# A change to a kernel

A Trainium2 kernel in raw Bass. Each change is traced through the code before it is run; then its result is given, and at the end why.

## The inputs

From the reference program:

~~~python
D_MODEL = 1024
BATCH = 1
SEQ = 128
DEPTH = 2
DEC_BATCH = 1
DEC_SEQ = 512
PAST_LEN = 128
GRID_W = 64
HEAD_DIM = 64
N_RET_HEADS = 8
N_NA_HEADS = 8
RET_WIDTH = N_RET_HEADS * HEAD_DIM
NA_WIDTH = N_NA_HEADS * HEAD_DIM
MIX_WIDTH = RET_WIDTH + NA_WIDTH
IN_WIDTH = 4 * RET_WIDTH + 3 * NA_WIDTH
D_FF = 2816
CONV_W = 3
CHUNK = 128
NA_KH_MAX = 8
NA_KW = 16
NA_QB = 16
NA_KB = 2 * NA_KW
ATTN_QBLOCK = 128
ROPE_BASE = 10000.0
EPS = 1e-6
NEG_INF = -1e9
kernel_name = "hymba_retention_natten_prefix_dit"
_drawn_inputs = setup_inputs
def setup_inputs(seed: int = 0) -> dict:
    key = jax.random.key(seed)
    ks = jax.random.split(key, 24)
    f32 = jnp.float32
    def nrm(k, shape, scale):
        return scale * jax.random.normal(k, shape, f32)
    decay_base = jnp.log(jnp.power(2.0, 5.0 + jnp.arange(N_RET_HEADS, dtype=f32)) - 1.0)
    return {
        'x_prompt': nrm(ks[0], (BATCH, SEQ, D_MODEL), 1.0),
        'x_sample': nrm(ks[1], (DEC_BATCH, DEC_SEQ, D_MODEL), 1.0),
        'c': nrm(ks[2], (DEC_BATCH, D_MODEL), 1.0),
        'cache_na_k': nrm(ks[3], (DEC_BATCH, DEPTH, PAST_LEN, N_NA_HEADS, HEAD_DIM), 1.0),
        'cache_na_v': nrm(ks[4], (DEC_BATCH, DEPTH, PAST_LEN, N_NA_HEADS, HEAD_DIM), 1.0),
        'state_ret_fwd': nrm(ks[5], (DEC_BATCH, DEPTH, N_RET_HEADS, HEAD_DIM, HEAD_DIM), 0.5),
        'state_ret_bwd': nrm(ks[6], (DEC_BATCH, DEPTH, N_RET_HEADS, HEAD_DIM, HEAD_DIM), 0.5),
        'c_ctx': nrm(ks[7], (D_MODEL,), 1.0),
        'ada_w': nrm(ks[8], (DEPTH, D_MODEL, 6 * D_MODEL), 0.5 * D_MODEL ** -0.5),
        'ada_b': nrm(ks[9], (DEPTH, 6 * D_MODEL), 0.02),
        'g_pre_mix': 1.0 + nrm(ks[10], (DEPTH, D_MODEL), 0.05),
        'g_post_mix': 1.0 + nrm(ks[11], (DEPTH, D_MODEL), 0.05),
        'g_pre_ffn': 1.0 + nrm(ks[12], (DEPTH, D_MODEL), 0.05),
        'g_post_ffn': 1.0 + nrm(ks[13], (DEPTH, D_MODEL), 0.05),
        'w_in': nrm(ks[14], (DEPTH, D_MODEL, IN_WIDTH), D_MODEL ** -0.5),
        'ret_decay_fwd': decay_base + nrm(ks[15], (DEPTH, N_RET_HEADS), 0.1),
        'ret_decay_bwd': decay_base + nrm(ks[16], (DEPTH, N_RET_HEADS), 0.1),
        'na_rpb': nrm(ks[17], (DEPTH, N_NA_HEADS, 2 * NA_KH_MAX - 1, 2 * NA_KW - 1), 0.5),
        'w_out': nrm(ks[18], (DEPTH, MIX_WIDTH, D_MODEL), MIX_WIDTH ** -0.5),
        'w_up': nrm(ks[19], (DEPTH, D_MODEL, 2 * D_FF), D_MODEL ** -0.5),
        'conv_w': nrm(ks[20], (DEPTH, CONV_W, 2 * D_FF), CONV_W ** -0.5),
        'conv_b': nrm(ks[21], (DEPTH, 2 * D_FF), 0.02),
        'w_down': nrm(ks[22], (DEPTH, D_FF, D_MODEL), D_FF ** -0.5),
    }
def setup_inputs(seed=0):
    import zlib
    import numpy as np
    out = dict(_drawn_inputs(seed))
    spreads = {}
    factors = {'state_ret_fwd': 8.0, 'state_ret_bwd': 8.0, 'conv_b': 5.187}
    for name, (base, spread) in spreads.items():
        noise = np.random.default_rng([zlib.crc32(name.encode()), seed]).standard_normal(out[name].shape)
        drawn = base * np.exp(spread * noise) if base else spread * noise
        out[name] = jnp.asarray(drawn.astype(out[name].dtype))
    for name, factor in factors.items():
        out[name] = (out[name] * factor).astype(out[name].dtype)
    return out
~~~

## The kernel

This version passes the check below. Parts that the changes do not touch are left out, as marked.

~~~python
from contextlib import ExitStack
import numpy as np
import concourse.bass as bass
# ... lines 4 to 10 stand in the diff
P = 128
D = 1024
DEPTH = 2
CTX = 128
LAT = 512
TOK = CTX + LAT
NT = TOK // P
# ... lines 18 to 20 left out
DH = 64
H = 8
HP = H // 2
# ... lines 24 to 26 left out
W = 512
# ... lines 28 to 31 left out
BIG = 3.0e38
# ... lines 33 to 39 stand in the diff
G_IN = NB_IN * 4
# ... lines 41 to 83 left out
def build(nc, t):
    with ExitStack() as ctx:
        def sem(name):
            return ctx.enter_context(nc.semaphore(name))
        def sb(name, shape, dt=F32, stack=ctx):
            return stack.enter_context(nc.sbuf_tensor(name, shape, dt))
        x = sb("x", [P, NT, D])
        raw = sb("raw", [P, SLOTS, 1024])
        w_hi = sb("w_hi", [P, SLOTS, 1024], F32R)
# ... lines 93 to 100 stand in the diff
        ada_sq = sb("ada_sq", [P, D])
        par = sb("par", [P, NPAR])
        mod = sb("mod", [P, ADA, 2])
# ... lines 104 to 111 stand in the diff
        ctx_v = sb("ctx_v", [P, H, DH])
# ... lines 113 to 118 left out
        gn = sb("gn", [P, 4, NT, H])
# ... lines 120 to 127 left out
        with ExitStack() as s:
            y_ffn = sb("y_ffn", [P, NT, W], F32, s)
            zt_ffn = sb("zt_ffn", [P, D], F32, s)
        aT_lo = sb("aT_lo", [P, KD, TOK], F32R)
        with ExitStack() as s:
            qT = sb("qT", [P, HP, TOK], F32, s)
            with ExitStack() as s2:
                xc = sb("xc", [P, NT, W], F32, s2)
            with ExitStack() as s2:
                vn = sb("vn", [P, NT, W], F32, s2)
            kT = sb("kT", [P, HP, TOK], F32, s)
            vt = sb("vt", [P, NT, H, DH], F32, s)
            sg = sb("sg", [P, NT, W], F32, s)
            with ExitStack() as s2:
                xsq = sb("xsq", [P, NT, W], F32, s2)
# ... lines 143 to 161 stand in the diff
            diag = sb("diag", [P, NT, P], F32, s)
            tf = sb("tf", [P, 2, TOK], F32, s)
            y_mix = sb("y_mix", [P, NT, W], F32, s)
# ... lines 165 to 172 left out
        bank = [ctx.enter_context(nc.psum_tensor(f"bank{i}", [P, 512], F32)) for i in range(8)]
        CTX_BANK = (4, 7)
        PER, PRIME, LEAD = {}, {}, {}
        def counted(name, per, prime=0, lead=0):
            s_ = sem(name)
            PER[s_], PRIME[s_], LEAD[s_] = per, prime, lead
            return s_
# ... lines 180 to 188 left out
        par_in = counted("par_in", 16 * 6)
        bias_in = counted("bias_in", 16)
# ... lines 191 to 197 stand in the diff
        pre_std = counted("pre_std", 2 * NT)
# ... lines 199 to 206 left out
        rope_done = counted("rope_done", 2 * NT)
# ... lines 208 to 226 stand in the diff
        gn_step = counted("gn_step", 5 * NT)
        gn_sq = counted("gn_sq", NT)
        gn_std = counted("gn_std", NT)
        ret_done = counted("ret_done", NT)
        bias_done = counted("bias_done", NBIAS)
# ... lines 232 to 267 left out
        def at(s_, layer, n):
            return layer * PER[s_] + (n + PRIME[s_] + LEAD[s_])
# ... lines 270 to 279 left out
        halves = [(DH * (h % 2), h // 2) for h in range(H)]
# ... lines 281 to 284 left out
        qk_blocks = [0, 1, 5, 6]
# ... lines 286 to 292 stand in the diff
            sp_.dma_start(cond[:].rearrange("p c d -> p (c d)"), t["cond"].to_broadcast([P, 2 * D])).then_inc(cond_in, 16)
            sp_.wait_ge(primed, 1)
            def stream(layer, first, last):
                with sp_.Fori(first, last) as r:
# ... lines 297 to 307 left out
            with sp_.Fori(0, DEPTH) as layer:
                lay = bass.ds(layer, 1)
                for dst, src in [(par[:], t["par"][lay].rearrange("o p n -> p (o n)")),
# ... lines 311 to 314 left out
                                 (ctx_v[:, :, 0:DH], t["ctx_v"][lay].rearrange("o p h d -> (o p) h d"))]:
                    sp_.dma_start(dst, src).then_inc(par_in, 16)
                stream(layer, 0, BIAS_ROUND)
                sp_.dma_start(bias_raw[:], t["bias"][lay].rearrange("o p n -> p (o n)")).then_inc(bias_in, 16)
                sp_.wait_ge(st_done, at(st_done, layer, 1))
                sp_.dma_start(t["st"][lay].rearrange("o p n -> (o p) n"), stt[:]).then_inc(kv_out, 16)
                sp_.wait_ge(in_copied, at(in_copied, layer, 3 * NT))
                sp_.dma_start(t["nv"][lay].rearrange("o p n -> (o p) n"), vn[:, 0, :]).then_inc(kv_out, 16)
                sp_.dma_start(vt[:, 0, :, 0:DH], vn[:, 0, :].rearrange("p (h d) -> p h d", h=H)).then_inc(v_moved, 16)
                for r in range(ROWS):
                    tt, p0 = 1 + r // 2, GRID_W * (r % 2)
                    for jb in range(NQB):
                        sp_.dma_start(vt[CB * r:CB * (r + 1), 1 + jb, :, 0:DH],
# ... lines 328 to 330 left out
                sp_.wait_ge(in_copied, at(in_copied, layer, 4 * NT + 1))
                sp_.dma_start(t["nk"][lay].rearrange("o p n -> (o p) n"), tm[:, 0, :]).then_inc(kv_out, 16)
                stream(layer, BIAS_ROUND + 4, ROUNDS)
            for tt in range(NT):
                sp_.wait_ge(x_done, DEPTH * 2 * NT + NT + tt + 1)
                dst = t["yp"] if tt == 0 else t["ys"][(tt - 1) * P:tt * P, :]
# ... lines 337 to 348 stand in the diff
                        bias[:, :, e_, :].rearrange("p h (r c) -> p h r c", c=CB),
# ... lines 350 to 357 stand in the diff
            return w_used, at(w_used, layer, 4 * b + 4)
# ... lines 359 to 377 left out
        def blk(ap):
            return ap.rearrange("p (a q) -> p a q", a=4)
# ... lines 380 to 384 left out
        def _(act):
# ... lines 386 to 394 left out
            def pre_norm(w, layer):
                for tt in range(NT):
# ... lines 397 to 400 left out
                    act.activation(std[:, tt:tt + 1], ssq[:, 0, tt:tt + 1], ACT.Sqrt, bias=eps[:],
                                   scale=1.0 / D).then_inc(pre_std, 1)
# ... lines 403 to 405 left out
                for k in range(KD):
                    i = KD * w + k
                    act.wait_ge(norm_mod, at(norm_mod, layer, i + 1))
# ... lines 409 to 429 stand in the diff
                if b == 6:
                    act.wait_ge(v_moved, at(v_moved, layer, PER[v_moved]))
                    act.wait_ge(kv_out, at(kv_out, layer, 32))
                for tt in range(NT):
                    act.wait_ge(qk_tp, at(qk_tp, layer, NT * qk_blocks.index(b) + tt + 1))
# ... lines 435 to 449 left out
            def half_squares(w, n, layer):
                for tt in range(NT):
# ... lines 452 to 457 left out
                    if n == 1:
                        act.wait_ge(y_base, at(y_base, layer, w + 1))
                        act.activation(std[:, tt:tt + 1], ssq[:, 1, tt:tt + 1], ACT.Sqrt, bias=base[:, tt:tt + 1],
                                       scale=1.0 / D).then_inc(post_std, 1)
            with act.Fori(0, DEPTH) as the_layer:
                layer = stage(act, the_layer)
                pre_norm(0, layer)
                act.wait_ge(lg_step, at(lg_step, layer, LG_ABS))
                act.activation(lgt[:, 2, :], lgt[:, 1, :], ACT.Exp, scale=-1.0).then_inc(lg_exp, 1)
                for b in range(NB_IN):
                    layer = stage(act, the_layer)
                    if b - 1 in qk_blocks:
                        qk_evac(b - 1, layer)
# ... lines 471 to 482 stand in the diff
                        act.wait_ge(*tile_done(b, tt, layer))
                        src = bank[in_bank(b, tt)][:]
                        if b == 3:
                            act.activation(sg[:, tt, :], src, ACT.Silu).then_inc(in_copied, 1)
                            continue
                        if b == 2:
                            act.activation(vt[:, tt, :, 0:DH], src.rearrange("p (h d) -> p h d", h=H),
                                           ACT.Copy).then_inc(in_copied, 1)
                        else:
                            act.activation((vn if b == 4 else tm)[:, tt, :], src, ACT.Copy).then_inc(in_copied, 1)
# ... lines 493 to 507 stand in the diff
                            act.activation(xsq[:, tt, :], xc[:, tt, :], ACT.Square).then_inc(gn_sq, 1)
                        act.wait_ge(st_mm, at(st_mm, layer, 1))
                        act.activation(stt[:], bank[5][:], ACT.Copy).then_inc(st_done, 1)
                        for i in range(NT):
                            tt = (i + 1) % NT
                            act.wait_ge(gn_step, at(gn_step, layer, 2 * NT + i + 1))
                            act.activation(gn[:, 3, tt, :], gn[:, 2, tt, :], ACT.Sqrt, bias=eps[:],
                                           scale=1.0 / DH).then_inc(gn_std, 1)
                qk_evac(6, layer)
                layer = stage(act, the_layer)
                for tt in range(NT):
                    act.wait_ge(mix_tp, at(mix_tp, layer, tt + 1))
                    act.activation(aT_hi[:, 0:HP, tt * P:(tt + 1) * P], blk(bank[MIX_BANKS[tt]][:]),
                                   ACT.Copy).then_inc(mix_hi, 1)
# ... lines 522 to 591 left out
        def _(dve):
# ... lines 593 to 655 left out
            def decays(layer):
# ... lines 657 to 681 left out
                dve.scalar_tensor_tensor(T[3], T[3], 1.0, T[1], ALU.add, ALU.mult).then_inc(lg_step, 1)
                n += 1
                dve.tensor_scalar(T[2], lg_in, 0.0, None, ALU.min).then_inc(lg_step, 1)
                n += 1
                after()
                dve.scalar_tensor_tensor(lg[:].rearrange("p a h -> p (a h)"), T[3], -2.0, T[2], ALU.mult,
# ... lines 688 to 694 stand in the diff
                                    ).then_inc(lg_step, 1)
            def rotate(b, layer):
                for tt in range(NT):
                    ps_ = bank[in_bank(b, tt)]
                    dve.wait_ge(*tile_done(b, tt, layer))
# ... lines 700 to 707 stand in the diff
                    src = ps_[:].rearrange("p (h g e f) -> p h g e f", h=H, g=2, e=2)
                    swp = t1[:, 1, :].rearrange("p (h g e f) -> p h g e f", h=H, g=2, e=2)
                    sin = rope[:, 1, tt - 1, :].rearrange("p (g e f) -> p g e f", g=2, e=2)
                    if tt > 1:
                        dve.wait_ge(rope_done, at(rope_done, layer, NT * b + tt))
                    dve.tensor_tensor(t1[:, 0, :].rearrange("p (h d) -> p h d", h=H),
                                      ps_[:].rearrange("p (h d) -> p h d", h=H),
                                      rope[:, 0, tt - 1, :].unsqueeze(1).to_broadcast([P, H, DH]),
                                      ALU.mult).then_inc(rope_part, 1)
                    for e_ in range(2):
                        dve.tensor_tensor(swp[:, :, :, e_, :], src[:, :, :, 1 - e_, :],
                                          sin[:, :, e_, :].unsqueeze(1).to_broadcast([P, H, 2, 16]),
# ... lines 720 to 767 stand in the diff
                    dve.tensor_scalar(gn[:, 1, tt, :], gn[:, 0, tt, :], -1.0 / DH, None, ALU.mult).then_inc(gn_step, 1)
                    dve.wait_ge(gn_step, at(gn_step, layer, 2 * i + 2))
                    dve.tensor_tensor(xc[:, tt, :].rearrange("p (h d) -> p h d", h=H), o,
                                      gn[:, 1, tt, :].unsqueeze(2).to_broadcast([P, H, DH]),
                                      ALU.add).then_inc(gn_read, 1)
                for i in range(NT):
                    tt = (i + 1) % NT
                    dve.wait_ge(gn_sq, at(gn_sq, layer, i + 1))
                    dve.tensor_reduce(gn[:, 2, tt, :], xsq[:, tt, :].rearrange("p (h d) -> p h d", h=H), AX.X,
                                      ALU.add).then_inc(gn_step, 1)
                for i in range(NT):
                    tt = (i + 1) % NT
                    n = 3 * NT + 2 * i
                    dve.wait_ge(gn_std, at(gn_std, layer, i + 1))
                    dve.reciprocal(gn[:, 3, tt, :], gn[:, 3, tt, :]).then_inc(gn_step, 1)
                    dve.wait_ge(gn_step, at(gn_step, layer, n + 1))
                    x3 = xc[:, tt, :].rearrange("p (h d) -> p h d", h=H)
                    dve.tensor_tensor(x3, x3, gn[:, 3, tt, :].unsqueeze(2).to_broadcast([P, H, DH]),
                                      ALU.mult).then_inc(gn_step, 1)
                    dve.wait_ge(gn_step, at(gn_step, layer, n + 2))
                    dve.tensor_tensor(sg[:, tt, :], xc[:, tt, :], sg[:, tt, :], ALU.mult).then_inc(ret_done, 1)
            def post_norm(w, layer):
                gb, y, z = (gb_ffn, y_ffn, zt_ffn) if w else (gb_mix, y_mix, zt)
                dve.wait_ge(gb_done, at(gb_done, layer, 4 * w + 4))
# ... lines 792 to 821 left out
            with dve.Fori(0, DEPTH) as the_layer:
# ... lines 823 to 829 left out
                for b in range(NB_IN):
                    layer = stage(dve, the_layer)
                    col = ADA_FIRST + 4 * (b + 1)
# ... lines 833 to 835 left out
                    ada(col + 1, layer)
                    split_lo(4 * (b + 1) + 2, layer)
                    if b < 2:
# ... lines 839 to 848 stand in the diff
                        ada(col + 3, layer)
# ... lines 850 to 853 left out
                for tt in range(NT):
                    dve.wait_ge(mix_hi, at(mix_hi, layer, tt + 1))
                    dst = (slice(None), slice(0, HP), slice(tt * P, (tt + 1) * P))
# ... lines 857 to 861 left out
                for i in range(NU + 6):
# ... lines 863 to 887 left out
                    if 1 <= i <= NU:
                        u = i - 1
                        n = P * (1 + len(key_blocks(UNITS[u][0])[0]))
                        sum_, r_ = esum[:, u % 4, 0:1], 2 * u
# ... lines 892 to 959 left out
        def _(pe):
# ... lines 961 to 978 left out
            def qk_transposes(b, tts, layer):
# ... lines 980 to 984 left out
                for tt in tts:
# ... lines 986 to 991 left out
                    i_.then_inc(qk_tp, 1)
            def bank_free(b, tt, layer):
                if b == 0:
                    if tt == 4:
                        pe.wait_ge(norm_mod, at(norm_mod, layer, KD))
# ... lines 997 to 1003 stand in the diff
                if b == 5 and tt < 2:
                    if tt == 0:
                        pe.wait_ge(gn_read, at(gn_read, layer, NT))
# ... lines 1007 to 1009 left out
                if tt < 2 and b - 2 in qk_blocks:
                    pe.wait_ge(qk_T, at(qk_T, layer, NT * qk_blocks.index(b - 2) + NT))
# ... lines 1012 to 1018 left out
            def in_granule(b, q, layer):
                g = 4 * b + q
                pe.wait_ge(*freed(stream_of(g), layer))
                for tt in range(NT):
                    if q == 0:
                        bank_free(b, tt, layer)
                    out, tok = bank[in_bank(b, tt)], slice(tt * P, (tt + 1) * P)
                    for kk in range(2):
# ... lines 1027 to 1029 left out
                        i_ = mm3(out[:], aT_hi[:, k, tok], aT_lo[:, k, tok],
                                 w_hi[:, g % 4, kk * W:(kk + 1) * W], w_lo[:, g % 4, kk * W:(kk + 1) * W],
                                 k == 0, k == KD - 1)
                    if tt == NT - 1:
# ... lines 1034 to 1090 stand in the diff
                part = slice(hs, hs + DH)
# ... lines 1092 to 1095 left out
                if jb == NQB:
                    pe.matmul(out[:, 0:P], qT[part, a, 0:P], kT[part, a, 0:P], start=True, stop=True).then_inc(na_s, 1)
# ... lines 1098 to 1115 left out
            def na_values(u, layer):
                jb, h = UNITS[u]
                keys, _ = key_blocks(jb)
                hs, a = halves[h]
# ... lines 1120 to 1138 left out
            with pe.Fori(0, DEPTH) as the_layer:
# ... lines 1140 to 1239 left out
                for n in range(2):
# ... lines 1241 to 1245 left out
                    def down_tile(i, tt):
                        for kk, kt in enumerate(DOWN_KT[i]):
                            q = kt % 4
                            tok = slice(tt * P, (tt + 1) * P)
# ... lines 1250 to 1273 left out
def constants():
# ... lines 1275 to 1279 left out
    for g, p in enumerate((pos // GRID_W, pos % GRID_W)):
        ang = p[:, None].astype(f) * inv[None, :]
        cos[:, g] = np.cos(ang)[:, None]
        sin[:, g, 0], sin[:, g, 1] = -np.sin(ang), np.sin(ang)
# ... lines 1284 to 1292 stand in the diff
    ok = np.stack([k < c + half,
                   k - CB >= c - half,
                   (k >= c - half) & (k < c + half),
# ... lines 1296 to 1302 stand in the diff
    f = np.float32
    a["xp"], a["xs"] = inp["x_prompt"][0], inp["x_sample"][0]
    a["cond"] = np.stack([inp["c_ctx"], inp["c"][0]]).reshape(1, 2 * D)
# ... lines 1306 to 1359 left out
~~~

## The check

Each version is built for the chip and then run in the instruction-level simulator with its race detector on. The run must end, and the outputs must be finite and agree with the reference within bounds. A version can fail by a data race, a semaphore race, a deadlock, NaN or inf, wrong values, a read of memory that it has not written, or a refusal by the build. The simulator fills memory that was never written with NaN and refuses most reads of bytes that still belong to an earlier tile. The race detector takes semaphore waits and drains, with what follows from them, as order. Queue order serves between TensorE's matmuls and transposes, except in the row-tile case below; on another engine it does not order a compute instruction's write after an earlier compute instruction's read, whatever the distance. It also counts as data races, when nothing orders them, two engines on one PSUM bank and 32-partition quadrant, reads included; two matmuls from different row tiles of one tiling mode into one bank and quadrant; and two Pool instructions in which different Q7 cores both read or both write the same 16 partitions, the cores being counted from each operand's start partition. A wait on an engine's compute instruction covers its earlier compute instructions. Most reads of SBUF or PSUM bytes last written under another tensor's name are refused, padding included.

## Change 1, to the kernel above

~~~diff
--- before.py
+++ after.py
@@ -4,7 +4,6 @@
 from concourse import mybir
 F32 = mybir.dt.float32
 F32R = mybir.dt.float32r
-F16 = mybir.dt.float16
 ACT = mybir.ActivationFunctionType
 ALU = mybir.AluOpType
 AX = mybir.AxisListType
@@ -33,7 +32,7 @@
 SCALE = DH ** -0.5
 CB = 16
 NQB = GRID_W // CB
-DIST = 7 * P
+NC = NT - 1
 SLOTS = 4
 ADA = 6 * KD
 ADA_FIRST = 2 * KD
@@ -93,8 +92,8 @@
         w_lo = sb("w_lo", [P, SLOTS, 1024], F32R)
         ident = sb("ident", [P, P])
         rope = sb("rope", [P, 2, NT - 1, DH])
-        dist = sb("dist", [P, DIST], F16)
-        qpos = sb("qpos", [P, 2, LAT], F16)
+        dist = sb("dist", [P, 2, P])
+        qpos = sb("qpos", [P, 2, P])
         kpos = sb("kpos", [P, 2])
         masks = sb("masks", [P, NBIAS, CB])
         cond = sb("cond", [P, 2, D])
@@ -104,8 +103,8 @@
         dec = sb("dec", [P, 2, H])
         lgt = sb("lgt", [P, 4, 2 * H])
         lg = sb("lg", [P, 2, H])
-        nlg = sb("nlg", [P, H])
         lgp = sb("lgp", [P, 2, HP])
+        cdec = sb("cdec", [P, 2, HP])
         kdec = sb("kdec", [P, 2, H])
         st0 = sb("st0", [P, 2, HP, DH])
         ctx_kT = sb("ctx_kT", [P, HP, P])
@@ -143,19 +142,19 @@
             with ExitStack() as s2:
                 t1 = sb("t1", [P, 2, W], F32, s2)
             with ExitStack() as s2:
-                toe = sb("toe", [P, 2, DIST], F32, s2)
-                qf = sb("qf", [P, 2, 2, LAT], F32, s2)
-                pr = sb("pr", [P, 4, LAT], F32, s2)
-                kp = sb("kp", [P, H, DH], F32, s2)
-                kd = sb("kd", [P, 2, H, DH], F32, s2)
+                dtab = sb("dtab", [P, 2, HP, P], F32, s2)
+                qexp = sb("qexp", [P, HP, 2, P], F32, s2)
+                qf = sb("qf", [P, 2, HP, 2, P], F32, s2)
+                pr = sb("pr", [P, 2, 2, HP, P], F32, s2)
+                sst = sb("sst", [P, NC - 1, 2, HP, DH], F32, s2)
+                kdc = sb("kdc", [P, H, DH], F32, s2)
             with ExitStack() as s2:
                 bias_raw = sb("bias_raw", [P, H * ROWS, 3 * CB], F32, s2)
                 bias = sb("bias", [P, H, NBIAS, P], F32, s2)
                 stt = sb("stt", [P, W], F32, s2)
                 with ExitStack() as s3:
-                    oT = sb("oT", [P, HP, TOK], F32, s3)
-                with ExitStack() as s3:
                     tm = sb("tm", [P, NT, W], F32, s3)
+                    kdf = sb("kdf", [P, 2, H, DH], F32, s3)
                 sp = sb("sp", [P, 4, W], F32, s2)
                 pt = sb("pt", [P, 2, W], F32, s2)
         with ExitStack() as s:
@@ -191,7 +190,7 @@
         kv_out = counted("kv_out", 16 * 3)
         v_moved = counted("v_moved", 16 * (1 + ROWS * NQB))
         mod_done = counted("mod_done", 5)
-        lg_step = counted("lg_step", 19)
+        lg_step = counted("lg_step", 18)
         lg_exp = counted("lg_exp", 1)
         kdec_done = counted("kdec_done", 1)
         pre_sq = counted("pre_sq", 2 * NT)
@@ -208,19 +207,18 @@
         in_copied = counted("in_copied", 5 * NT)
         qk_tp = counted("qk_tp", 4 * NT)
         qk_T = counted("qk_T", 4 * NT)
-        kp_done = counted("kp_done", 1)
-        kd_done = counted("kd_done", 1)
-        toe_lin = counted("toe_lin", H)
-        toe_min = counted("toe_min", H)
-        toe_exp = counted("toe_exp", H)
-        toe_done = counted("toe_done", H)
-        qf_exp = counted("qf_exp", HP)
-        qf_done = counted("qf_done", HP)
-        ret_s = counted("ret_s", 5 * H)
-        ret_p = counted("ret_p", 5 * H)
-        ret_av = counted("ret_av", 5 * H)
-        ret_oT = counted("ret_oT", HP + 1)
-        ret_tp = counted("ret_tp", NT)
+        kd_done = counted("kd_done", 8)
+        dt_lin = counted("dt_lin", 3)
+        dt_exp = counted("dt_exp", 1)
+        dt_done = counted("dt_done", 1)
+        qexp_done = counted("qexp_done", 1)
+        qf_done = counted("qf_done", NC)
+        inc_mm = counted("inc_mm", NC - 1)
+        sst_mul = counted("sst_mul", NC - 1)
+        sst_done = counted("sst_done", NC - 1)
+        ret_s = counted("ret_s", 2 * NT)
+        ret_p = counted("ret_p", 2 * NT)
+        ret_o = counted("ret_o", NT)
         st_mm = counted("st_mm", 1)
         st_done = counted("st_done", 1)
         gn_read = counted("gn_read", NT)
@@ -286,7 +284,7 @@
         GB_BANKS = [5, 6, 7, 4]
         MIX_BANKS = [3, 4, 5, 6, 3]
         NA_BANKS = [0, 1, 2, 7]
-        RET_BANKS = [5, 6, 7, 2, 3]
+        RET_BANKS = [(6, 7), (4, 5)]
         out_bank = [[0, 1, 2, 3, 4], [5, 6, 7, 0, 1]]
         @block.sync
         def _(sp_):
@@ -337,12 +335,38 @@
                 sp_.dma_start(dst, x[:, tt, :]).then_inc(y_out, 16)
             sp_.wait_ge(y_out, 16 * NT)
             sp_.wait_ge(kv_out, 16 * 3 * DEPTH)
+        MOD_PRE, MOD_ALL = 2, 5
+        LG_ABS, LG_ALL = 2, 18
         @block.gpsimd
         def _(pool):
             for n, (s_, k) in enumerate((s_, k) for s_, k in PRIME.items() if k):
                 pool.memset(prime[:, n:n + 1], 0.0).then_inc(s_, k)
             pool.memset(eps[:], EPS).then_inc(primed, 1)
+            def exponents(dst, d):
+                return pool.tensor_tensor(
+                    dst, dist[:, d, :].unsqueeze(1).unsqueeze(1).to_broadcast([P, 2, HP, P]),
+                    lg[:, d, :].rearrange("p (i e) -> p e i", e=2).unsqueeze(3).to_broadcast([P, 2, HP, P]), ALU.mult)
             with pool.Fori(0, DEPTH) as layer:
+                pool.wait_ge(lg_step, at(lg_step, layer, LG_ALL))
+                exponents(dtab[:], 0).then_inc(dt_lin, 1)
+                exponents(pr[:, 0], 1).then_inc(dt_lin, 1)
+                pool.wait_ge(dt_lin, at(dt_lin, layer, 2))
+                pool.tensor_tensor(dtab[:], dtab[:], pr[:, 0], ALU.add).then_inc(dt_lin, 1)
+                def decayed(dst, tt, d):
+                    return pool.tensor_tensor(dst, tm[:, tt, :].rearrange("p (h d) -> p h d", h=H),
+                                              kdec[:, d, :].unsqueeze(2).to_broadcast([P, H, DH]), ALU.mult)
+                pool.wait_ge(kdec_done, at(kdec_done, layer, 1))
+                pool.wait_ge(rope_done, at(rope_done, layer, 2 * NT))
+                pool.wait_ge(qk_tp, at(qk_tp, layer, 2 * NT))
+                for dst, tt in ((kdc[:], 0), (kdf[:, 0], 2), (kdf[:, 1], 3)):
+                    decayed(dst, tt, 0).then_inc(kd_done, 1)
+                decayed(tm[:, 1, :].rearrange("p (h d) -> p h d", h=H), 1, 0).then_inc(kd_done, 1)
+                pool.wait_ge(kd_done, at(kd_done, layer, 3))
+                for tt in (4, 3, 2, 0):
+                    decayed(tm[:, tt, :].rearrange("p (h d) -> p h d", h=H), tt, 1).then_inc(kd_done, 1)
+                pool.wait_ge(dt_exp, at(dt_exp, layer, 1))
+                pool.tensor_tensor(dtab[:], dtab[:], ident[:].unsqueeze(1).unsqueeze(1).to_broadcast([P, 2, HP, P]),
+                                   ALU.add).then_inc(dt_done, 1)
                 pool.wait_ge(bias_in, at(bias_in, layer, 16))
                 for e_, part in enumerate([1, 0, 1, 2, 1]):
                     pool.tensor_tensor(
@@ -350,8 +374,6 @@
                         bias_raw[:].rearrange("p (h r) k -> p h r k", h=H)[:, :, :, part * CB:(part + 1) * CB],
                         masks[:, e_, :].unsqueeze(1).unsqueeze(1).to_broadcast([P, H, ROWS, CB]),
                         ALU.add).then_inc(bias_done, 1)
-        MOD_PRE, MOD_ALL = 2, 5
-        LG_ABS, LG_ALL = 2, 19
         def tile_done(b, tt, layer):
             if tt < NT - 1:
                 return in_done, at(in_done, layer, (NT - 1) * b + tt + 1)
@@ -409,21 +431,17 @@
                     act.activation(aT_hi[:, k, :], tf[:, k % 2, :], ACT.Copy).then_inc(norm_hi, 1)
                 for g in range(first + 2, first + 4):
                     split_hi(g, layer)
-            def toe_table(h, layer):
-                if h >= 2:
-                    act.wait_ge(ret_p, at(ret_p, layer, 5 * (h - 1)))
-                act.activation(toe[:, h % 2, :], dist[:], ACT.Copy, scale=lg[:, 0, h:h + 1]).then_inc(toe_lin, 1)
-                act.wait_ge(toe_min, at(toe_min, layer, h + 1))
-                act.activation(toe[:, h % 2, :], toe[:, h % 2, :], ACT.Exp).then_inc(toe_exp, 1)
-            def query_decay(a, layer):
-                if a >= 2:
-                    act.wait_ge(ret_av, at(ret_av, layer, 10 * (a - 1)))
-                act.activation(qf[:, a % 2, 0, :], qpos[:, 0, :], ACT.Exp, scale=lgp[:, 0, a:a + 1])
-                act.activation(qf[:, a % 2, 1, :], qpos[:, 1, :], ACT.Exp,
-                               scale=lgp[:, 1, a:a + 1]).then_inc(qf_exp, 1)
-            def pair_out(a, layer):
-                act.wait_ge(ret_av, at(ret_av, layer, 10 * (a + 1)))
-                act.activation(oT[:, a, 0:LAT], bank[a % 2][:], ACT.Copy).then_inc(ret_oT, 1)
+            def decay_tables(layer):
+                act.wait_ge(lg_step, at(lg_step, layer, LG_ALL))
+                for d in range(2):
+                    act.activation(kdec[:, d, :], lg[:, d, :], ACT.Exp, scale=kpos[:, d:d + 1])
+                act.activation(cdec[:], lgp[:], ACT.Exp, scale=float(P)).then_inc(kdec_done, 1)
+                for a in range(HP):
+                    for d in range(2):
+                        i_ = act.activation(qexp[:, a, d, :], qpos[:, d, :], ACT.Exp, scale=lgp[:, d, a:a + 1])
+                i_.then_inc(qexp_done, 1)
+                act.wait_ge(dt_lin, at(dt_lin, layer, 3))
+                act.activation(dtab[:], dtab[:], ACT.Exp).then_inc(dt_exp, 1)
             def qk_evac(b, layer):
                 dst = qT if b in (0, 5) else kT
                 scale = SCALE if b in (0, 5) else 1.0
@@ -471,12 +489,7 @@
                     for q in range(3):
                         split_hi(4 * (b + 1) + q, layer)
                     if b == 3:
-                        act.wait_ge(lg_step, at(lg_step, layer, LG_ALL))
-                        for d in range(2):
-                            i_ = act.activation(kdec[:, d, :], lg[:, d, :], ACT.Exp, scale=kpos[:, d:d + 1])
-                        i_.then_inc(kdec_done, 1)
-                        toe_table(0, layer)
-                        query_decay(0, layer)
+                        decay_tables(layer)
                     for tt in range(NT):
                         if b < 2:
                             break
@@ -493,15 +506,6 @@
                     split_hi(4 * (b + 1) + 3, layer)
                     if b == 3:
                         layer = stage(act, the_layer)
-                        for h in range(H):
-                            if h + 1 < H:
-                                toe_table(h + 1, layer)
-                            if h % 2 == 0 and h // 2 + 1 < HP:
-                                query_decay(h // 2 + 1, layer)
-                            if h % 2 and h > 1:
-                                pair_out(h // 2 - 1, layer)
-                        pair_out(HP - 1, layer)
-                        act.activation(oT[:, :, LAT:TOK], blk(bank[4][:]), ACT.Copy).then_inc(ret_oT, 1)
                         for i in range(NT):
                             tt = (i + 1) % NT
                             act.wait_ge(gn_read, at(gn_read, layer, i + 1))
@@ -688,7 +692,6 @@
                                          ALU.add).then_inc(lg_step, 1)
                 n += 1
                 after()
-                dve.tensor_scalar(nlg[:], lg[:, 1, :], -1.0, None, ALU.mult).then_inc(lg_step, 1)
                 for p in range(2):
                     dve.tensor_copy(lgp[DH * p:DH * (p + 1), :, :],
                                     lg[DH * p:DH * (p + 1), :, :].rearrange("p a (i e) -> p a i e", e=2)[:, :, :, p]
@@ -700,8 +703,6 @@
                     if b == 1:
                         dve.wait_ge(qk_tp, at(qk_tp, layer, tt + 1))
                     if tt == 0:
-                        if b == 1:
-                            dve.tensor_copy(kp[:], ps_[:].rearrange("p (h d) -> p h d", h=H)).then_inc(kp_done, 1)
                         dve.tensor_copy(tm[:, 0, :], ps_[:]).then_inc(rope_done, 1)
                         continue
                     n = 3 * (4 * b + tt - 1)
@@ -720,48 +721,48 @@
                                           ALU.mult).then_inc(rope_part, 1)
                     dve.wait_ge(rope_part, at(rope_part, layer, n + 3))
                     dve.tensor_tensor(tm[:, tt, :], t1[:, 0, :], t1[:, 1, :], ALU.add).then_inc(rope_done, 1)
-            def toe_lower(h, layer):
-                dve.wait_ge(toe_lin, at(toe_lin, layer, h + 1))
-                dve.scalar_tensor_tensor(toe[:, h % 2, :], dist[:], nlg[:, h:h + 1], toe[:, h % 2, :],
-                                         ALU.mult, ALU.min).then_inc(toe_min, 1)
-            def toe_diagonal(h, layer):
-                dve.wait_ge(toe_exp, at(toe_exp, layer, h + 1))
-                dve.tensor_tensor(toe[:, h % 2, 3 * P:4 * P], toe[:, h % 2, 3 * P:4 * P], ident[:],
-                                  ALU.add).then_inc(toe_done, 1)
-            def decay_queries(a, layer):
-                dve.wait_ge(qf_exp, at(qf_exp, layer, a + 1))
-                dve.tensor_tensor(qf[:, a % 2, :, :], qf[:, a % 2, :, :],
-                                  qT[:, a, P:TOK].unsqueeze(1).to_broadcast([P, 2, LAT]), ALU.mult).then_inc(qf_done, 1)
+            def decay_queries(c, layer):
+                if c == 0:
+                    dve.wait_ge(qexp_done, at(qexp_done, layer, 1))
+                    dve.wait_ge(qk_T, at(qk_T, layer, 2 * NT))
+                if c >= 2:
+                    dve.wait_ge(ret_o, at(ret_o, layer, c - 1))
+                dve.tensor_tensor(qf[:, c % 2], qT[:, :, P + P * c:2 * P + P * c].unsqueeze(2).to_broadcast([P, HP, 2, P]),
+                                  qexp[:], ALU.mult).then_inc(qf_done, 1)
+            def chunk_states(layer):
+                dve.wait_ge(kdec_done, at(kdec_done, layer, 1))
+                dve.wait_ge(par_in, at(par_in, layer, 96))
+                for s in range(NC - 1):
+                    old = sst[:, s - 1] if s else st0[:]
+                    if s:
+                        dve.wait_ge(sst_done, at(sst_done, layer, s))
+                    dve.tensor_tensor(sst[:, s], old, cdec[:].unsqueeze(3).to_broadcast([P, 2, HP, DH]),
+                                      ALU.mult).then_inc(sst_mul, 1)
+                    dve.wait_ge(sst_mul, at(sst_mul, layer, s + 1))
+                    dve.wait_ge(inc_mm, at(inc_mm, layer, s + 1))
+                    dve.tensor_tensor(sst[:, s], bank[1 + s][:].rearrange("p (d a e) -> p d a e", d=2, a=HP), sst[:, s],
+                                      ALU.add).then_inc(sst_done, 1)
+            def weigh_scores(c, layer):
+                for e in range(2):
+                    dve.wait_ge(ret_s, at(ret_s, layer, 2 * c + e + 1))
+                    if c == 0:
+                        dve.wait_ge(dt_done, at(dt_done, layer, 1))
+                    if c >= 2:
+                        dve.wait_ge(ret_o, at(ret_o, layer, c - 1))
+                    dve.tensor_tensor(pr[:, c % 2, e], blk(bank[RET_BANKS[c % 2][e]][:]), dtab[:, e],
+                                      ALU.mult).then_inc(ret_p, 1)
             def retention(layer):
-                dve.wait_ge(kdec_done, at(kdec_done, layer, 1))
-                for d in range(2):
-                    i_ = dve.tensor_tensor(kd[:, d, :, :], kp[:], kdec[:, d, :].unsqueeze(2).to_broadcast([P, H, DH]),
-                                           ALU.mult)
-                i_.then_inc(kd_done, 1)
-                for h in range(H):
-                    if h + 1 < H:
-                        toe_lower(h + 1, layer)
-                    if h == 0:
-                        dve.wait_ge(toe_done, at(toe_done, layer, 1))
-                    for j in range(5):
-                        u = 5 * h + j
-                        n = LAT if j < 4 else P
-                        off = 3 * P - P * j if j < 4 else 3 * P
-                        dve.wait_ge(ret_s, at(ret_s, layer, u + 1))
-                        if u >= 4:
-                            dve.wait_ge(ret_av, at(ret_av, layer, u - 3))
-                        if j == 0 and h:
-                            dve.wait_ge(toe_done, at(toe_done, layer, h + 1))
-                        dve.tensor_tensor(pr[:, u % 4, 0:n], bank[RET_BANKS[j]][:, 0:n], toe[:, h % 2, off:off + n],
-                                          ALU.mult).then_inc(ret_p, 1)
-                    if h + 1 < H:
-                        toe_diagonal(h + 1, layer)
-                    if h % 2 == 0 and h // 2 + 1 < HP:
-                        decay_queries(h // 2 + 1, layer)
+                decay_queries(0, layer)
+                weigh_scores(0, layer)
+                chunk_states(layer)
+                for c in range(1, NT):
+                    if c < NC:
+                        decay_queries(c, layer)
+                    weigh_scores(c, layer)
             def group_norm(layer):
                 for i in range(NT):
                     tt = (i + 1) % NT
-                    dve.wait_ge(ret_tp, at(ret_tp, layer, i + 1))
+                    dve.wait_ge(ret_o, at(ret_o, layer, i + 1))
                     o = bank[(tt - 1) % NT][:].rearrange("p (h d) -> p h d", h=H)
                     dve.tensor_reduce(gn[:, 0, tt, :], o, AX.X, ALU.add).then_inc(gn_step, 1)
                     dve.wait_ge(gn_step, at(gn_step, layer, 2 * i + 1))
@@ -839,10 +840,6 @@
                         rotate(b, layer)
                     if b == 2:
                         decays(layer)
-                    if b == 3:
-                        toe_lower(0, layer)
-                        toe_diagonal(0, layer)
-                        decay_queries(0, layer)
                     split_lo(4 * (b + 1) + 3, layer)
                     if b + 1 < NB_IN:
                         ada(col + 2, layer)
@@ -997,7 +994,7 @@
                     return
                 if b == 4:
                     if tt == 0:
-                        pe.wait_ge(ret_p, at(ret_p, layer, 5 * H))
+                        pe.wait_ge(ret_p, at(ret_p, layer, 2 * NT))
                     else:
                         pe.wait_ge(gn_read, at(gn_read, layer, tt))
                     return
@@ -1034,57 +1031,67 @@
                         i_.then_inc(w_used, 1)
                     elif q == 3:
                         i_.then_inc(in_done, 1)
-            def ret_scores(u, layer):
-                h, j = divmod(u, 5)
-                hs, a = halves[h]
-                part = slice(hs, hs + DH)
-                if u >= 5:
-                    pe.wait_ge(ret_p, at(ret_p, layer, u - 4))
-                if j < 4:
-                    i_ = pe.matmul(bank[RET_BANKS[j]][:], kT[part, a, P + P * j:2 * P + P * j], qT[part, a, P:TOK],
-                                   start=True, stop=True)
-                else:
-                    i_ = pe.matmul(bank[RET_BANKS[j]][:, 0:P], kT[part, a, 0:P], qT[part, a, 0:P], start=True, stop=True)
-                i_.then_inc(ret_s, 1)
-            def ret_values(u, layer):
-                h, j = divmod(u, 5)
-                hs, a = halves[h]
-                part = slice(hs, hs + DH)
-                out = bank[a % 2][part, :]
-                pe.wait_ge(ret_p, at(ret_p, layer, u + 1))
-                if j == 4:
-                    pe.matmul(bank[4][part, a * P:(a + 1) * P], vt[:, 0, h, 0:DH], pr[:, u % 4, 0:P], start=True,
-                              stop=True).then_inc(ret_av, 1)
-                    return
-                if j == 0:
-                    pe.wait_ge(qf_done, at(qf_done, layer, a + 1))
-                    if h % 2 == 0 and a >= 2:
-                        pe.wait_ge(ret_oT, at(ret_oT, layer, a - 1))
-                i_ = pe.matmul(out, vt[:, 1 + j, h, 0:DH], pr[:, u % 4, :], start=j == 0, stop=j == 3)
-                if j == 0:
-                    for d in range(2):
-                        i_ = pe.matmul(out, st0[part, d, a, :], qf[part, a % 2, d, :], start=False, stop=False)
-                i_.then_inc(ret_av, 1)
+            def ret_scores(c, layer):
+                tok = slice(P + P * c, 2 * P + P * c) if c < NC else slice(0, P)
+                if c == 1:
+                    pe.wait_ge(in_copied, at(in_copied, layer, 2 * NT))
+                if c >= 2:
+                    pe.wait_ge(ret_p, at(ret_p, layer, 2 * c - 2))
+                for a in range(HP):
+                    for e in range(2):
+                        part = slice(DH * e, DH * (e + 1))
+                        i_ = pe.matmul(bank[RET_BANKS[c % 2][e]][:, a * P:(a + 1) * P], kT[part, a, tok], qT[part, a, tok],
+                                       start=True, stop=True)
+                        if a == HP - 1:
+                            i_.then_inc(ret_s, 1)
+            def ret_increments(s, layer):
+                pe.wait_ge(in_copied, at(in_copied, layer, NT + s + 2))
+                pe.wait_ge(kd_done, at(kd_done, layer, (5, 6, 7)[s]))
+                for d in range(2):
+                    tt = 1 + s if d == 0 else NC - s
+                    kd = tm[:, tt, :].rearrange("p (h d) -> p h d", h=H) if d or s == 0 else kdf[:, s - 1]
+                    for h in range(H):
+                        hs, a = halves[h]
+                        col = (HP * d + a) * DH
+                        i_ = pe.matmul(bank[1 + s][hs:hs + DH, col:col + DH], kd[:, h, :], vt[:, tt, h, :],
+                                       start=True, stop=True)
+                i_.then_inc(inc_mm, 1)
+            def ret_values(c, layer):
+                pe.wait_ge(ret_p, at(ret_p, layer, 2 * c + 2))
+                if c == 0:
+                    pe.wait_ge(sst_done, at(sst_done, layer, NC - 1))
+                if c < NC:
+                    pe.wait_ge(qf_done, at(qf_done, layer, c + 1))
+                for h in range(H):
+                    hs, a = halves[h]
+                    part = slice(hs, hs + DH)
+                    out = bank[c][:, h * DH:(h + 1) * DH]
+                    i_ = pe.matmul(out, pr[:, c % 2, h % 2, a, :], vt[:, (c + 1) % NT, h, :], start=True, stop=c == NC)
+                    if c < NC:
+                        for d in range(2):
+                            s = c if d == 0 else NC - 1 - c
+                            old = sst[part, s - 1, d, a, :] if s else st0[part, d, a, :]
+                            i_ = pe.matmul(out, qf[part, c % 2, a, d, :], old, start=False, stop=d == 1)
+                i_.then_inc(ret_o, 1)
             def retention(layer):
                 pe.wait_ge(par_in, at(par_in, layer, 96))
-                pe.wait_ge(in_copied, at(in_copied, layer, 2 * NT))
-                for u in range(5 * H + 3):
-                    if u < 5 * H:
-                        ret_scores(u, layer)
-                    if u >= 3:
-                        ret_values(u - 3, layer)
-                pe.wait_ge(kd_done, at(kd_done, layer, 1))
-                pe.wait_ge(ret_p, at(ret_p, layer, 5 * H))
+                pe.wait_ge(qk_T, at(qk_T, layer, 2 * NT))
+                pe.wait_ge(in_copied, at(in_copied, layer, NT))
+                ret_scores(0, layer)
+                for s in range(NC - 1):
+                    ret_increments(s, layer)
+                for c in range(NT):
+                    if c < NC:
+                        ret_scores(c + 1, layer)
+                    ret_values(c, layer)
+                pe.wait_ge(kd_done, at(kd_done, layer, 8))
+                pe.wait_ge(ret_p, at(ret_p, layer, 2 * NC))
                 for d in range(2):
                     for h in range(H):
-                        i_ = pe.matmul(bank[5][DH * d:DH * (d + 1), h * DH:(h + 1) * DH], kd[:, d, h, :],
+                        kd = tm[:, 0, :].rearrange("p (h d) -> p h d", h=H) if d else kdc[:]
+                        i_ = pe.matmul(bank[5][DH * d:DH * (d + 1), h * DH:(h + 1) * DH], kd[:, h, :],
                                        vt[:, 0, h, 0:DH], start=True, stop=True)
                 i_.then_inc(st_mm, 1)
-                pe.wait_ge(ret_oT, at(ret_oT, layer, HP + 1))
-                for i in range(NT):
-                    for a in range(HP):
-                        i_ = pe.transpose(bank[i][:, a * P:(a + 1) * P], oT[:, a, i * P:(i + 1) * P], ident[:])
-                    i_.then_inc(ret_tp, 1)
             def na_scores(u, layer):
                 jb, h = UNITS[u]
                 hs, a = halves[h]
@@ -1284,9 +1291,8 @@
     rope = np.stack([cos.reshape(LAT, DH), sin.reshape(LAT, DH)])
     rope = rope.reshape(2, NT - 1, P, DH).transpose(2, 0, 1, 3)
     p = np.arange(P)
-    dist = np.arange(DIST)[None, :] - 3 * P - p[:, None]
-    i = np.arange(LAT)
-    qpos = np.broadcast_to(np.stack([i + 1, LAT - i])[None], (P, 2, LAT))
+    dist = np.maximum(np.stack([p[None, :] - p[:, None], p[:, None] - p[None, :]], 1), 0)
+    qpos = np.broadcast_to(np.stack([p + 1, P - p])[None], (P, 2, P))
     kpos = np.stack([P - 1 - p, p], 1)
     c, k = p[:, None] % CB, np.arange(CB)[None, :]
     half = CB // 2
@@ -1296,7 +1302,7 @@
                    k + CB < c + half,
                    k >= c - half], 1)
     masks = np.where(ok, 0.0, NEG)
-    return {n: np.ascontiguousarray(v, dtype=np.float16 if n in ("dist", "qpos") else f) for n, v in
+    return {n: np.ascontiguousarray(v, dtype=f) for n, v in
             dict(ident=np.eye(P), rope=rope, dist=dist, qpos=qpos, kpos=kpos, masks=masks).items()}
 def layout(inp):
     a = constants()
~~~

### Trace

1. The hunks, in order.
- `F16` goes; `DIST` becomes `NC = 4`.
- `dist` and `qpos` become fp32 `[P,2,P]`; `nlg` goes, `cdec` comes.
- New in the retention scope: `dtab, qexp, qf, pr, sst, kdc`. `oT` goes; `kdf` follows `tm`.
- `lg_step` per layer goes 19 to 18; new semaphores `kd_done`(8), `dt_lin`, `dt_exp`, `dt_done`, `qexp_done`, `qf_done`, `inc_mm`, `sst_mul`, `sst_done`, `ret_s`/`ret_p`(10), `ret_o`(5).
- `RET_BANKS = [(6,7),(4,5)]`.
- Pool gains the exponent table and the decayed keys, some in place in `tm`.
- ACT gains `decay_tables` and loses `toe_table`, `query_decay`, `pair_out`.
- DVE loses `nlg` and `kp`, gains `decay_queries`, `chunk_states`, `weigh_scores`; `group_norm` waits on `ret_o`.
- PE: `bank_free` count; new `ret_scores`, `ret_increments`, `ret_values`; the transposes go.
- Host constants are reshaped.

2. Space per partition. Old retention scope: 7168+8192+8192+2048+4096 = 29696 bytes. New: 4096+4096+8192+8192+6144+2048 = 32768. Sibling scope: 12288+20480+2048+10240+4096+8192+4096 = 61440, up by 4096 for `kdf`. `dist` and `qpos` shrink by 1792. The full total cannot be formed.

3. Aliasing. Offsets count from the common start of the `s2` scopes, each tensor after the last. `dtab` 0–4096, `qexp` –8192, `qf` –16384, `pr` –24576, `sst` –30720, `kdc` –32768. Opposite: `bias_raw` 0–12288, `bias` –32768, `stt` –34816, then `tm`, `kdf`. So `tm`, `kdf`, `stt` clear the retention tensors. `t1` and `xsq` lie over `dtab`.
- Pool writes `dtab` after `lg_step >= 18`. `decays` runs at `b == 2`, after both `rotate` calls; a wait on DVE covers its earlier reads of `t1`.
- `xsq` is written after `gn_read` 1. On DVE `group_norm`'s call site is left out; its function follows `retention`, whose last `dtab` and `qexp` reads are DVE instructions. `xsq[:,4]` (8192–10240) overlaps `qf[:,0]`, written at i=3 after `gn_read` 4, hence `ret_o` 4, past the last `qf` read.
- The wait before the `bias_raw` DMA lies in `stream`, which is left out.

4. `lg_step`: one increment removed, constant lowered by one; the counts agree.

5. Pool. Every operand starts at partition 0 over 128 partitions in SBUF, so each core keeps its own 16. `dt_lin` 2 orders the add. In-place writes to `tm` follow `rope_done` 10 and `qk_tp` 10, the last transpose of block 1. Tiles 0, 2, 3 are read for increments 1–3; `pool.wait_ge(kd_done, ... 3)` precedes their overwriting. Increments 5, 6, 7, 8 are tiles 4, 3, 2, 0. `ret_increments` s=0 needs `tm[1]`, `tm[4]` (5); s=1 `kdf[0]`, `tm[3]` (6); s=2 `kdf[1]`, `tm[2]` (7). The waits match. The final add waits `dt_exp`, which waits `dt_lin` 3.

6. Deadlock? ACT at b=3 waits for `dt_lin` 3, which needs only `decays`. Pool's `qk_tp` 10 comes from block 1 transposes, evacuated at ACT's b=2. PE: scores(0), increments, scores(1), values(0) waiting on `sst_done` 3 and `qf_done` 1. DVE: queries(0), weigh(0), `chunk_states`, then queries(2) waits `ret_o` 1, which values(0) gives without it. No cycle forms.

7. Input banks. `in_copied` counts 5 per block for b=2..6, so block 2 is 1–5 and block 3 is 6–10. `in_bank` is left out. Increments into bank 1+s wait for counts 7, 8, 9; scores(1) into banks 4, 5 waits 10; values(0) into bank 0 follows it. scores(0) into banks 6, 7 waits only for count 5; whether block 3 uses them is not printed.

8. Score banks. c=2 reuses (6,7) after `ret_p` 2, c=3 reuses (4,5) after 4, c=4 after 6: each is the end of weigh(c−2). `ret_s` 2c+1 sits on the last e=0 matmul, so DVE reads bank 6 while only bank 7 is still written. The operands e=0 start at partition 0 and e=1 at partition 64, two row tiles, and they go to different banks. values(4) writes bank 4 after `ret_p` 10, above weigh(3) at 8. The state matmuls into bank 5 wait `ret_p` 8. values(1..3) overwrite banks 1–3 after `sst_done` 3. All of these close.

9. Increments. K=128, so there is one row tile; outputs at partitions 0 or 64, columns (4d+a)·64 up to 512, each a single `start=True, stop=True` matmul. The Trainium skill, "PSUM — Partial Sum Buffer", says the start flag clears bits and leaves data, so earlier columns survive. DVE reads after `inc_mm`. Both halves of all 512 columns are written.

10. `ret_values`, c=0, by hand; output `bank[0]`, all 128 partitions.
- h=0: `pr × vt`, K=128, columns 0–64, start. Then two matmuls with `qf[0:64]`, `st0/sst[0:64]`: K=64, M=128, row tile 0.
- h=1: K=128, columns 64–128. Then `qf[64:128]`, `sst[64:128]`: K=64, M=128, row tile 64, again `bank[0]`, all four quadrants.
Are the row-tile-0 matmuls of h=0 ordered with the row-tile-64 matmuls of h=1? No `pe.wait_ge` and no drain stand inside `for h in range(H)`; the only increment is `i_.then_inc(ret_o, 1)` after the loop. The check states that queue order does not serve across row tiles and counts two matmuls from different row tiles of one tiling mode into one bank and quadrant as a race. The same PSUM page says different row tiles must not reach one bank together and that software has to synchronise them; disjoint columns do not help. One full-array matmul lies between the two pairs, but the check names only waits and drains as order there. The removed code wrote `bank[a % 2][part, :]`, so row tile 0 hit quadrants 0–1 and row tile 64 quadrants 2–3; the new output spans all partitions for both. This is a conflict, repeated for each neighbouring pair of heads at c=0..3.

11. Accumulation. Each head's group finishes before the next start clears the bank's bits, so no partial sum is lost.

12. Values. `dist[p,0,q] = max(q−p,0)` with key p, query q; plus `ident` gives 2 on the diagonal. Forward state after step s adds chunk s; backward adds tile 4−s, used by c at s=3−c: c=0 takes `sst[2]` (tiles 4,3,2), c=3 takes `st0`. `qpos` p+1 and 128−p fit, given the sign convention of `lg[:,1]`, whose lines are partly left out. `dtab[:, e, i]` is head 2i+e, matching `pr[:, c%2, h%2, a]`.

13. Remaining waits. `cdec` is covered by `kdec_done`; `qf` and `pr` slot reuse waits `ret_o` c−1. Weigh(0) overwrites Pool's scratch `pr[:,0]` after `dt_done`. The `vt` reads of tile 4 in increments follow counts ≥ 7.

14. Weighing. Semaphore counts, aliasing and arithmetic close on the printed lines; space and `in_bank` stay unseen. The fault of step 10 is structural and is met at values(0) of layer 0. Its one doubt is whether the detector treats the intervening K=128 matmul as order. The forecast is a data race on `bank[0]` between row tiles 0 and 64.

Verdict before the run: it fails with a data race (chance of passing: 40 in 100).

### Result

The version failed with a data race.

~~~text
PsumBankConflict: PSUM bank conflict (core 0): PE WRITE(bank0) and the earlier PE WRITE(bank0) both use PSUM bank 0, partitions 0-31, and nothing orders them: the earlier instruction is PE instruction #627 and engine PE is only synchronized with PE instructions through #616. PSUM collision: two Tensor Engine matmuls from different row tiles (stationary operands at SBUF partitions 0 and 64, tiling mode 64x128) write the same PSUM bank quadrant (partitions 0-127 and 0-127) without ordering. The PE array runs different row tiles of one tiling mode concurrently; on trn2 this is NRT error 1004 (PSUM_COLLISION) at 4 or more fp32 columns per matmul and silently wrong sums at 1-2 columns.
Prior Instruction I-5804 :  PE Matmult out=[dt.float32@bank0_set:[[512, 128], [1, 64]]] in=[dt.float32@sst_set+1280:[[1536, 64], [1, 64]], dt.float32@qf_set+128:[[2048, 64], [1, 128]]] start_tensor_calc=False stop_tensor_calc=True tile_size=(64, 128) tile_position=(0, 0) 
Current Instruction I-5806 :  PE Matmult out=[dt.float32@bank0_set+64:[[512, 128], [1, 64]]] in=[dt.float32@st0_set+32768:[[512, 64], [1, 64]], dt.float32@qf_set+131072:[[2048, 64], [1, 128]]] start_tensor_calc=False stop_tensor_calc=False tile_size=(64, 128) tile_position=(64, 0) 
~~~

## Trying a fix

Step 10 found this fault. PE writes I-5804 (row tile 0, h=0, `sst`) and I-5806 (row tile 64, h=1, `st0`) meet in `bank0`, and the detector does not take the K=128 matmul between them as order. A completion wait can repair it; running even heads first needs only one per chunk.

~~~diff
--- before.py
+++ after.py
@@ -219,4 +219,5 @@
         ret_s = counted("ret_s", 2 * NT)
         ret_p = counted("ret_p", 2 * NT)
+        ret_even = counted("ret_even", NC)
         ret_o = counted("ret_o", NT)
         st_mm = counted("st_mm", 1)
@@ -1063,5 +1064,7 @@
                 if c < NC:
                     pe.wait_ge(qf_done, at(qf_done, layer, c + 1))
-                for h in range(H):
+                for h in [*range(0, H, 2), *range(1, H, 2)]:
+                    if c < NC and h == 1:
+                        pe.wait_ge(ret_even, at(ret_even, layer, c + 1))
                     hs, a = halves[h]
                     part = slice(hs, hs + DH)
@@ -1073,4 +1076,6 @@
                             old = sst[part, s - 1, d, a, :] if s else st0[part, d, a, :]
                             i_ = pe.matmul(out, qf[part, c % 2, a, d, :], old, start=False, stop=d == 1)
+                        if h == H - 2:
+                            i_.then_inc(ret_even, 1)
                 i_.then_inc(ret_o, 1)
             def retention(layer):
~~~

All row-tile-0 state matmuls of a chunk complete before `ret_even` lets head 1 start, so no row-tile-64 write can meet them. Each head still closes its group before the next start. Four increments per layer match `counted("ret_even", NC)`, and the wait follows its own increment, so no deadlock arises. The change removed one semaphore more than it added. The unseen bias DMA wait and bank map remain the risk; a pass is more likely than not. Chance of passing: 77 in 100.

The patched version passed the check.

The run confirms that a completion wait between even and odd heads cures the conflict, and that the outputs agree with the reference; the patched version was not run on a chip. A completion wait is not the only possible repair: separate banks or quadrants for the two row tiles would also keep their writes apart. All matmuls of the change stay. In the output of chunks 0 to 3 the state matmuls of row tile 64 now wait for those of row tile 0, and the full-array matmuls of the odd heads wait as well. The printed lines show no other place to mend.

## Why change 1 failed

The Trainium skill, "PSUM — Partial Sum Buffer", decides the case: different row tiles may not write one bank and quadrant together unless software synchronises them. Before the change `bank[a % 2][part, :]` protected these lines by giving each row tile its own quadrants.

On a chip, overlapping row tiles with 64 columns raise error 1004; whether the full-array matmul between this pair prevents the overlap is not run.

The trace in hindsight. Step 10 decided it, with the right bank, chunk, heads and row tiles. The result settles the doubt of step 14: the detector does not take the intervening K=128 matmul as order.

Step 2 is false in "= 61440, up by 4096". `sp` and `pt` are allocated after the `s3` scope closes, so they overlay `tm` and `kdf`: 34816 + max(14336, 12288) = 49152, against 47104 before, up by 2048. Step 1 is false where it calls `qf`, `pr`, `kd_done`, `qf_done`, `ret_s`, `ret_p`, `ret_scores` and `ret_values` new and says that DVE gains `decay_queries`: the earlier version already has these names, and the change redefines them.

Steps 2 and 3 rested on the unprinted `ROWS`, `NBIAS`, `stream` and call site of `group_norm`; step 7 on `in_bank`; step 12 on the sign of `lg`. The pass of the patched version bears these out as far as the check goes: the space sufficed, no further race was reported and the values agreed. The trace named no second fault, and none showed.

To carry over. When a change alters the operands or outputs of matmuls from different row tiles of one tiling mode, as here with slices that start at partitions 0 and 64, list the bank and quadrants that each row tile writes. Disjoint columns of one bank do not separate them; separate banks, separate quadrants, or a semaphore wait or drain between the writes do.
